# A change to a kernel

A Trainium2 kernel in raw Bass. Each change is traced through the code before it is run; then its result is given, and at the end why.

## The inputs

From the reference program:

~~~python
D_MODEL = 1024
BATCH = 1
SEQ = 256
DEPTH = 2
GRID_W = 64
CTX_LEN = 256
HEAD_DIM = 64
ATT_WIDTH = D_MODEL // 2
ML_WIDTH = D_MODEL // 4
POOL_WIDTH = D_MODEL - ATT_WIDTH - ML_WIDTH
MIX_WIDTH = ATT_WIDTH + ML_WIDTH + POOL_WIDTH
ATT_HEADS = ATT_WIDTH // HEAD_DIM
ATT_KV_HEADS = ATT_HEADS // 4
KV_WIDTH = ATT_KV_HEADS * HEAD_DIM
ML_HEADS = ML_WIDTH // HEAD_DIM
POOL_WINDOWS = (2, 4, 8, 16)
POOL_GROUPS = len(POOL_WINDOWS)
POOL_GROUP_DIM = POOL_WIDTH // POOL_GROUPS
N_GATES = 4 * ML_HEADS
IN_SPLITS = (ATT_WIDTH, KV_WIDTH, KV_WIDTH, ML_WIDTH, ML_WIDTH, ML_WIDTH, ML_WIDTH, N_GATES, POOL_WIDTH)
IN_WIDTH = sum(IN_SPLITS)
IN_OFFSETS = tuple(int(o) for o in np.cumsum(IN_SPLITS)[:-1])
D_FF = -(-8 * D_MODEL // (3 * 256)) * 256
Q_BLOCK = 128
CHUNK = 128
ROPE_THETA = 10000.0
EPS = 1e-6
F32 = jnp.float32
DEPTH_2 = 1
NORM_EPS = 1e-6
D_FF_2 = 2816
ATTN_HEAD_DIM = 64
ATTN_HEADS_PER_GROUP = 4
ATTN_GROUPS = ((128, 1), (512, 4), (2048, 16))
def setup_inputs(seed=0):
    out = dict(first_inputs(seed))
    for name, value in second_inputs(seed + 1).items():
        if name != "x":
            out[name + "_2"] = value
    return out
def setup_inputs(seed=0):
    import zlib
    import numpy as np
    out = dict(_drawn_inputs(seed))
    spreads = {}
    factors = {'q_norm': 8.0,
     'k_norm': 8.0,
     'ml_norm': 7.679,
     'gate_bias_2': 4.885,
     'rwkv_w2_2': 8.0,
     'rwkv_a0_2': 4.299,
     'rwkv_a2_2': 4.651,
     'rwkv_k_k_2': 5.367,
     'rwkv_k_a_2': 3.812,
     'rwkv_ln_w_2': 4.188,
     'rwkv_ln_b_2': 8.0,
     'ffn2_norm_2': 3.095}
    for name, (base, spread) in spreads.items():
        noise = np.random.default_rng([zlib.crc32(name.encode()), seed]).standard_normal(out[name].shape)
        drawn = base * np.exp(spread * noise) if base else spread * noise
        out[name] = jnp.asarray(drawn.astype(out[name].dtype))
    for name, factor in factors.items():
        out[name] = (out[name] * factor).astype(out[name].dtype)
    return out
~~~

## The kernel

This version passes the check below. Parts that the changes do not touch are left out, as marked.

~~~python
from contextlib import ExitStack
import numpy as np
import concourse.bass as bass
from concourse import mybir
F32 = mybir.dt.float32
F32R = mybir.dt.float32r
ALU = mybir.AluOpType
ACT = mybir.ActivationFunctionType
AX = mybir.AxisListType.X
P = 128
D = 1024
KT = D // P
T = 256
TA = 2 * T
# ... lines 15 to 28 left out
UNIT = 2048
# ... lines 30 to 32 left out
AQ, MQ, MO, MK, AK, FM_TILES = 0, 4, 6, 8, 10, 11
# ... lines 34 to 37 left out
def constant_table():
# ... lines 39 to 81 left out
    band = np.zeros((T, 4, T))
    for g, w in enumerate(POOL_WINDOWS):
        lo, hi = np.maximum(t - w // 2, 0), np.minimum(t + w // 2, T)
        s = t[:, None]
        band[:, g] = ((s >= lo) & (s < hi)) / (hi - lo).astype(f32)[None] - (s == t[None])
# ... lines 87 to 95 stand in the diff
    s, t = i[:, None] % CHUNK, np.arange(CHUNK)[None]
    c["gram"] = np.concatenate([s <= t, s < t, s <= t, s < t], 1) * 1.0
    c["eye64"] = (s == t) * 1.0
    lev, levT = [], []
    for l in range(LEVELS):
        b = 1 << l
        low = (s // (2 * b) == t // (2 * b)) & (s % (2 * b) >= b) & (t % (2 * b) < b)
        lev.append(low)
# ... lines 104 to 111 left out
    at, out = 0, {}
# ... lines 113 to 116 left out
CONSTS = constant_table()
COMMON = ("ident", "ones", "blockones", "fold")
BLOCK1 = ("rot1", "cos1", "sin1", "tri0", "tri1", "band", "sel")
BLOCK2 = tuple(k for k in CONSTS if k not in COMMON + BLOCK1)
CONST_AT, COMMON_N = column_map([(k, CONSTS[k].shape[1]) for k in COMMON])
# ... lines 122 to 141 left out
for _l in range(DEPTH):
# ... lines 143 to 153 left out
FM_ORDER = [(MK, True), (MQ, False), (AQ, False), (AQ + 2, False), (AK, True), (MO, False)]
FILL_FROM = 2
# ... lines 156 to 158 left out
    for i, (tile, full) in list(enumerate(FM_ORDER))[FILL_FROM:]:
# ... lines 160 to 180 left out
UNITS, FIRST_OF_KIND = [], {}
# ... lines 182 to 194 left out
for _i in range(ADA_FIRST):
    load_next("ada0", _i)
for _l in range(DEPTH):
    load_all(f"tma{_l}")
    for _i in range(FILL_FROM):
        load_next(f"fm{_l}", _i)
    for _n in range(-1, STEPS):
        for _x, (_p, _i) in enumerate(FILL_UNITS):
# ... lines 203 to 209 left out
        for _i in range(_f):
# ... lines 211 to 214 left out
        for _i in range(len(COLUMNS[f"down{_l}_{_x}"])):
# ... lines 216 to 220 left out
for _n, _, _ in PHASES[[n for n, _, _ in PHASES].index("up2_0"):]:
# ... lines 222 to 225 left out
GROUPS, FIRST_GROUP = [], {}
def groups(name, n, banks, act, dve, at=None):
    FIRST_GROUP[name] = len(GROUPS)
    for x in range(n):
        bank = (GROUPS[-1][0] + GROUPS[-1][1]) % 4 if GROUPS else 0
        bank += -bank % banks
        GROUPS.append((bank % 4 if at is None else at[x % len(at)], banks, act, dve))
def ffn_groups(r):
    n = TA if r == 0 else T
    for x, f in enumerate(FFN_PARTS[r]):
        groups(f"up{r}_{x}", f, 2 * n // 512, 1, 1)
        groups(f"down{r}_{x}", KT, 1, 0, 1)
FILL_BANKS = (5, 6)
for _l in range(DEPTH):
# ... lines 240 to 246 stand in the diff
ffn_groups(2)
for _i in range(6):
    groups(f"qk_{_i}", 1, 1, 1 - _i % 2, _i % 2)
FIRST_GROUP["qk"] = FIRST_GROUP["qk_0"]
groups("v", 2, 2, 1, 1)
groups("rkv", 14, 1, 1, 1, (0, 1))
groups("attn_up", 4, 1, 0, 1)
groups("rwkv_out", 4, 1, 0, 1)
groups("w_o", KT, 1, 0, 1)
ffn_groups(3)
ACT_EMPTIED = np.cumsum([g[2] for g in GROUPS]).tolist()
DVE_EMPTIED = np.cumsum([g[3] for g in GROUPS]).tolist()
BEFORE = [max([x for x in range(g) if GROUPS[x][0] < GROUPS[g][0] + GROUPS[g][1] and GROUPS[g][0] < GROUPS[x][0] + GROUPS[x][1]],
              default=None) for g in range(len(GROUPS))]
# ... lines 261 to 266 left out
for _u in SPLIT_UNITS:
    _n, _i = UNITS[_u][:2]
# ... lines 269 to 280 left out
    elif _n[:2] == "fm":
        _l = int(_n[2])
        _end = max(fill_group(_l, x) for x, p in enumerate(FILL[_l]) if p[:2] == ("fm", _i))
    elif _n[:3] == "tmb":
        _l = int(_n[3])
# ... lines 286 to 295 left out
for _s, _u in enumerate(SPLIT_UNITS):
    _n, _i = UNITS[_u][:2]
# ... lines 298 to 311 left out
class Chain:
    def __init__(self, eng, sem):
        self.eng, self.sem, self.n = eng, sem, 0
    def __call__(self, ins):
        ins.then_inc(self.sem, 1)
        self.n += 1
        self.eng.wait_ge(self.sem, self.n)
def build(nc, dram, out):
    ctx = ExitStack()
    with ctx:
        def sb(name, *shape):
            return ctx.enter_context(nc.sbuf_tensor(name, [P, *shape], F32))
        def sem(name):
# ... lines 325 to 330 stand in the diff
        scl = [sb(f"scl{x}", 2, KT, 2) for x in range(DEPTH)]
        eps_col = sb("eps_col", 4)
        late_gain, late_root = sb("late_gain", KT), sb("late_root", KT)
        AREA = 37888
        W_N = W_SLOTS * 2 * UNIT
        FIXED = AREA - 3 * TA - TA - 2 * TA
        PROJ, TM_AT = W_N, W_N + FM_TILES * TA
        H_IN = TM_AT + 4 * TM
        FREE = H_IN + 2 * KT * TA
# ... lines 340 to 346 left out
        assert FREE + 8096 <= AREA - 2 * TA and HIDDEN + 2 * FT * T <= FIXED and FREE2 + 3072 + 1824 <= FIXED
        def over(name, at, shape, dtype=F32R):
            with ExitStack() as room:
                if at:
                    room.enter_context(nc.sbuf_tensor(f"below_{name}", [P, at], F32))
                return room.enter_context(nc.sbuf_tensor(name, [P, *shape], dtype))
# ... lines 353 to 358 stand in the diff
        hidden_both = over("hidden_both", HIDDEN, [max(FFN_PARTS[0]), 2, TA])
        hidden_lat = over("hidden_lat", HIDDEN, [FT, 2, T])
        h_mix = over("h_mix", H_MIX, [KT, 2, T])
        attn = over("attn", ATTN, [2, 2, T])
        y_out = over("y_out", H_MIX, [KT, 2, T])
        merged = over("merged", FREE2, [KT, 2, T])
        work = sb("work", AREA)
        ps = ctx.enter_context(nc.psum_tensor("ps", [P, 8, 512], F32))
        def K(name):
            at, n = CONST_AT[name]
            return const[:, at:at + n]
        def C(name, j=0, n=1, rows=slice(0, P)):
            at, _ = PAR_AT[name]
            return par[rows, at + j:at + j + n]
# ... lines 373 to 383 left out
        proj = work[:, PROJ:TM_AT].rearrange("p (m t) -> p m t", t=TA)
        tm = work[:, TM_AT:H_IN].rearrange("p (k c) -> p k c", c=TM)
        par_in, const_in, first_in, x_in, second_in, lora2_in = (sem(f"{x}_in") for x in ("par", "const", "first", "x", "second", "lora2"))
        loaded = [sem(f"loaded{j}") for j in range(RING)]
        raw_done, unit_done = sem("raw_done"), sem("unit_done")
        w_high, w_low = sem("w_high"), sem("w_low")
        group_done, act_emptied, dve_emptied = sem("group_done"), sem("act_emptied"), sem("dve_emptied")
        chains = {e: sem(f"{e}_chain") for e in ("act", "dve", "pool")}
        stored = sem("stored")
# ... lines 393 to 406 left out
        def raw_unit(eng, x):
            u = RAW_UNITS[x]
            eng.wait_ge(loaded[u % RING], 16 * (u // RING + 1))
            return ring[:, u % RING, :]
        split_upto = {"act": 0, "dve": 0}
        def act_split(act, upto):
            while split_upto["act"] < min(upto, len(SPLIT_UNITS)):
# ... lines 414 to 417 left out
                if HAD[s] is not None:
                    kind, count = RELEASE[HAD[s]]
                    act.wait_ge(group_done if kind == "group" else unit_done, count)
                act.activation(slots[SLOT[s]][:, 0, 0:cols], ring[:, u % RING, 0:cols], ACT.Copy).then_inc(w_high, 1)
                split_upto["act"] += 1
        def dve_split(dve, upto):
            while split_upto["dve"] < min(upto, len(SPLIT_UNITS)):
# ... lines 425 to 428 left out
                dve.tensor_tensor(slots[SLOT[s]][:, 1, 0:cols], ring[:, u % RING, 0:cols], slots[SLOT[s]][:, 0, 0:cols],
                                  ALU.subtract).then_inc(w_low, 1)
# ... lines 431 to 433 left out
        def pe_group(pe, g):
            if (b := BEFORE[g]) is not None:
                if ACT_EMPTIED[b]:
                    pe.wait_ge(act_emptied, ACT_EMPTIED[b])
                if DVE_EMPTIED[b]:
                    pe.wait_ge(dve_emptied, DVE_EMPTIED[b])
# ... lines 440 to 448 left out
        def pe_residual(pe, phase, h, c0, n, kt, norm=None, order=None):
            s0, g0 = FIRST_OF_KIND[phase], FIRST_GROUP[phase]
            order = order or list(range(kt))
            for m in range(KT):
                bank = pe_group(pe, g0 + m)
                for x, k in enumerate(order):
# ... lines 455 to 459 left out
                    if x == kt - 1:
                        mm.then_inc(group_done, 1)
# ... lines 462 to 465 left out
        def dve_residual(dve, phase, c0, n, gates, norm=None):
            s0, g0 = FIRST_OF_KIND[phase], FIRST_GROUP[phase]
            kt = FFN_PARTS[int(phase[4])][int(phase[6])] if phase[:4] == "down" else KT
            for m in range(KT):
                dve_split(dve, s0 + ((m + 1) * kt - 1) // TPU + 1 + AHEAD)
                bank = GROUPS[g0 + m][0]
                dve.wait_ge(group_done, g0 + m + 1)
# ... lines 473 to 480 left out
                ins.then_inc(dve_emptied, 1)
# ... lines 482 to 485 left out
        def act_residual(act, phase, c0, n, norm=None):
            s0, g0 = FIRST_OF_KIND[phase], FIRST_GROUP[phase]
            kt = FFN_PARTS[int(phase[4])][int(phase[6])] if phase[:4] == "down" else KT
            for m in range(KT):
                act_split(act, s0 + ((m + 1) * kt - 1) // TPU + 1 + AHEAD)
                if norm is not None:
                    if m == KT - 1 and norm not in LATE:
                        act_root_ready(act)
                    act.wait_ge(dve_emptied, DVE_EMPTIED[g0 + m])
                    act_square(act, norm, m)
                    if norm in LATE:
                        act.activation(h_lat[:, m, 0, :], xT[:, m, T:TA], ACT.Copy, scale=gain_of(norm, m)).then_inc(h_high, 1)
        norm_sq, norm_add, norm_sum, norm_rt, norm_x = (sem(f"norm_{x}") for x in ("sq", "add", "sum", "rt", "x"))
        h_high, h_low = sem("h_high"), sem("h_low")
        x_ready = sem("x_ready")
# ... lines 501 to 524 left out
        def pe_square_sum(pe, m):
            pe.wait_ge(norm_sq, m + 1)
            pe.matmul(ps[:, 5, :], K("ones"), square[:, square_at(0, m), :], start=(m == 0), stop=(m == KT - 1)).then_inc(norm_sum, 1)
        def pe_square_sums(pe, r):
# ... lines 529 to 532 left out
            pe.matmul(ps[:, 5, 0:n], K("ones"), square[:, square_at(r, KT - 1), 0:n], start=False, stop=True).then_inc(norm_sum, 1)
# ... lines 534 to 545 left out
        def dve_norm(dve, r, dst, scale, low=None, before=None):
# ... lines 547 to 552 left out
            def low_part(m):
                h, shift = low
                for x, (lo, hi) in enumerate(norm_pieces(r)):
                    dve.wait_ge(h_high, H_DONE[r] + m * per + x + 1)
                    src, high, o = dst(m, lo, hi), h[:, m, 0, lo:hi], h[:, m, 1, lo:hi]
# ... lines 558 to 589 left out
        def dve_late_low(dve, norm, m):
            dve.wait_ge(h_high, H_DONE[LATE[norm]] + m + 1)
            dve.scalar_tensor_tensor(out=h_lat[:, m, 1, :], in0=xT[:, m, T:TA], scalar=gain_of(norm, m), in1=h_lat[:, m, 0, :],
                                     op0=ALU.mult, op1=ALU.subtract).then_inc(h_low, 1)
        late_v, late_rt, up_scaled = sem("late_v"), sem("late_rt"), sem("up_scaled")
# ... lines 595 to 629 left out
        h_gated = sem("h_gated")
        def hidden_done(r, x, f):
            return sum(FT for y in range(r)) + sum(FFN_PARTS[r][:x]) + f
        def pe_ffn(pe, r, norm, next_norm):
            hidden, h, n, c0 = ffn_operands(r)
            for x, f in enumerate(FFN_PARTS[r]):
                up = f"up{r}_{x}"
                for i in range(f):
# ... lines 638 to 648 left out
                    mm.then_inc(group_done, 1)
# ... lines 650 to 664 left out
        def act_ffn(act, r, next_norm):
            _, _, n, c0 = ffn_operands(r)
            for x, f in enumerate(FFN_PARTS[r]):
                up = f"up{r}_{x}"
                for i in range(f):
                    g = FIRST_GROUP[up] + i
                    act_split(act, FIRST_OF_KIND[up] + i + 1 + AHEAD)
                    act.wait_ge(group_done, g + 1)
# ... lines 673 to 686 left out
        def dve_ffn(dve, r, gates, next_norm):
            hidden, _, n, c0 = ffn_operands(r)
            for x, f in enumerate(FFN_PARTS[r]):
                up = f"up{r}_{x}"
                for i in range(f):
# ... lines 692 to 694 left out
                    if x and i == 0:
                        dve.wait_ge(group_done, g + 1)
                    if r >= 2:
                        if i == 0:
                            dve_late_root(dve, {2: 4, 3: 7}[r])
                        dve.wait_ge(group_done, g + 1)
# ... lines 701 to 704 left out
                    dve.tensor_tensor(t, t, up_banks(g, n)[1], ALU.mult).then_inc(dve_emptied, 1)
                    dve.wait_ge(dve_emptied, DVE_EMPTIED[g])
                    link(dve.tensor_copy(hidden[:, i, 0, :], t))
                    dve.tensor_tensor(hidden[:, i, 1, :], t, hidden[:, i, 0, :], ALU.subtract).then_inc(h_gated, 1)
# ... lines 709 to 711 left out
        cond_ready, ada_rows, ada_cols = (sem(f"ada_{x}") for x in ("cond", "rows", "cols"))
# ... lines 713 to 720 left out
            mm.then_inc(raw_done, 1)
        def ada_row(x):
            return (stage_buf if x < ADA_UNITS else square)[:, x % 2, 0:ADA_COLS]
# ... lines 724 to 730 stand in the diff
            act.activation(ada_row(x), ps[:, bank, 0:ADA_COLS], ACT.Copy).then_inc(ada_rows, 1)
        def pe_ada(pe):
            pe.wait_ge(cond_ready, 2)
# ... lines 734 to 771 left out
        p_in = [sem(f"p_in{b}") for b in range(2)]
        p_acc, p_taken = sem("p_acc"), sem("p_taken")
# ... lines 774 to 819 left out
        def unit_tokens(layer, full):
            return (0, TA) if full or layer < DEPTH - 1 else (T, T)
        def fm_out(layer, i, m):
            _, n = unit_tokens(layer, FM_ORDER[i][1])
            bank = GROUPS[FIRST_GROUP[f"fm{layer}_{i}"]][0]
            return ps[:, bank + m, 0:n] if n == TA else ps[:, bank, m * n:(m + 1) * n]
        def pe_project(pe, layer):
# ... lines 827 to 839 left out
            mm.then_inc(group_done, 1)
            for i, (tile, full) in enumerate(FM_ORDER[:FILL_FROM]):
                c0, n = unit_tokens(layer, full)
                s = FIRST_OF_KIND[f"fm{layer}"] + i
                pe_group(pe, FIRST_GROUP[f"fm{layer}_{i}"])
                pe_weights(pe, s)
                for m in range(2):
                    for k in range(KT):
                        mm = weight_tile(pe, fm_out(layer, i, m), s, (m * KT + k) * P, P, h_in[:, k, 0, c0:c0 + n],
# ... lines 849 to 851 left out
                mm.then_inc(group_done, 1)
            if layer == DEPTH - 1:
                pe.wait_ge(ml_abs, layer + 1)
                for x in range(EARLY[1] - 1):
                    pe_fill(pe, layer, x)
            pe_gate_columns(pe, layer)
# ... lines 858 to 863 stand in the diff
            eng.wait_ge(group_done, g + 1)
            bank = GROUPS[g][0] + 2 * me
            half = tm[:, 2 * me:2 * me + 2, :]
            copy(half[:, :, MG:AV], ps[:, bank:bank + 2, MG - 4:AV - 4])
            for tt in range(2):
                ins = copy(half[:, tt, MV:MG].rearrange("p (h c) -> p h c", h=4)[:, :, 0:HD],
                           ps[:, bank + tt, 0:4 * HD].rearrange("p (h c) -> p h c", h=4))
            ins.then_inc(mine, 1)
            split(eng, s0 + 2 + (me == 0))
            gate_rows(eng, layer)
# ... lines 874 to 887 stand in the diff
            return FIRST_OF_KIND[f"fm{layer}"] + FILL_FROM + sum(fill_split_step(layer, x) <= step for x in range(len(FILL_UNITS)))
        def pe_fill(pe, layer, x):
            phase, i, m, k0, k1, at, done = FILL[layer][x]
            s, g = FIRST_OF_KIND[f"{phase}{layer}"] + i, fill_group(layer, x)
            bank = GROUPS[g][0]
# ... lines 893 to 895 left out
            for k in range(k0, k1):
                if phase == "fm":
                    c0, n = unit_tokens(layer, FM_ORDER[i][1])
# ... lines 899 to 904 left out
            if done:
                mm.then_inc(group_done, 1)
# ... lines 907 to 910 left out
        def act_fill_pieces(act, layer, pieces):
            for x in pieces:
# ... lines 913 to 916 left out
                act.wait_ge(group_done, g + 1)
# ... lines 918 to 931 left out
        qk_ss, qk_rot, qk_r, qk_rt, qk_kb, qk_bc, qk_k = (sem(f"qk_{x}") for x in ("ss", "rot", "r", "rt", "kb", "bc", "k"))
# ... lines 933 to 955 left out
        def pe_qk_tile(pe, layer, step):
# ... lines 957 to 962 left out
            pe.matmul(ps[:, 4, 0:T], rot_gain[x // 4], proj[:, tile, T:TA], start=True, stop=True).then_inc(qk_rot, 1)
# ... lines 964 to 1006 left out
        def dve_keys(dve, layer):
            dve.wait_ge(qk_bc, layer + 1)
            dve.wait_ge(qk_r, 5 * layer + 5)
            dve.tensor_tensor(proj[:, AK, :], proj[:, AK, :], ps[:, 4, :], ALU.mult).then_inc(qk_k, 1)
        at_s, at_max, at_exp, at_p, at_t, at_pt, at_o, at_high, at_out = (
            sem(f"at_{x}") for x in ("scores", "max", "exp", "probs", "turned", "probsT", "o", "high", "out"))
# ... lines 1013 to 1018 left out
        def pe_attention(pe, layer):
# ... lines 1020 to 1023 left out
            for i in range(n + 2):
                if i == 1:
                    pe.wait_ge(pl_low, layer + 1)
                if i < n:
                    if i >= 2:
                        pe.wait_ge(at_exp, base + 2 * i - 2)
                    for x in (2 * i, 2 * i + 1):
                        qt, j, b, nk = units[x]
                        pe.matmul(ps[:, score_bank(x), 0:nk], proj[64 * b:64 * b + 64, AQ + j, qt * P:(qt + 1) * P],
                                  proj[64 * b:64 * b + 64, AK, 0:nk], start=True, stop=True).then_inc(at_s, 1)
# ... lines 1034 to 1059 left out
        def act_attention(act, layer):
            units, base = attention_units(layer), AT_BASE[layer]
            n = len(units)
            for i in range(n + 5):
# ... lines 1064 to 1074 left out
                if 2 <= i < n + 2:
# ... lines 1076 to 1080 left out
                    act.activation(probsT[x % 4][:, 0:nk], ps[:, 6 + x % 2, 0:nk], ACT.Copy).then_inc(at_pt, 1)
                if i >= 5 and units[i - 5][2] == 1:
# ... lines 1083 to 1085 left out
                    act.activation(mix[:, j, 0, qt * P:(qt + 1) * P], ps[:, (x // 2) % 2, 0:P], ACT.Copy).then_inc(at_high, 1)
        def dve_attention(dve, layer):
            units, base = attention_units(layer), AT_BASE[layer]
            n = len(units)
            for i in range(n + 6):
# ... lines 1091 to 1108 left out
                if i >= 6 and units[i - 6][2] == 1:
# ... lines 1110 to 1112 left out
                    dve.tensor_tensor(mix[:, j, 1, qt * P:(qt + 1) * P], ps[:, (x // 2) % 2, 0:P],
                                      mix[:, j, 0, qt * P:(qt + 1) * P], ALU.subtract).then_inc(at_out, 1)
        pl_mean, pl_in, pl_y, pl_high, pl_low = (sem(f"pl_{x}") for x in ("mean", "in", "y", "high", "low"))
# ... lines 1116 to 1149 left out
        def dve_pool_mix(dve, layer):
            c0, n = unit_tokens(layer, False)
            dve.wait_ge(pl_high, layer + 1)
            for g in range(2):
                ins = dve.scalar_tensor_tensor(out=mix[:, 6 + g, 1, c0:c0 + n], in0=ps[:, 5 + g, 0:n],
                                               scalar=C(f"pool_scale{layer}", g), in1=mix[:, 6 + g, 0, c0:c0 + n],
                                               op0=ALU.mult, op1=ALU.subtract)
            ins.then_inc(pl_low, 1)
        ml_t, ml_abs, ml_ln, ml_rows, ml_cols, ml_enm = (
            sem(f"ml_{x}") for x in ("gates_t", "abs", "ln", "rows", "cols", "enm"))
        ml_nb, ml_nbs, ml_s, ml_z, ml_e, ml_ez, ml_p, ml_num, ml_h = (
            sem(f"ml_{x}") for x in ("nb", "nb_sb", "s", "z", "e", "masked", "p", "num", "h"))
        ml_sq, ml_hn, ml_hT = (sem(f"ml_{x}") for x in ("sq", "hn", "hT"))
        ml_cols_taken = sem("ml_cols_taken")
        ma = Area(2 * 2 * UNIT, W_N)
        pbuf = ma(8 * TA).rearrange("p (s d t) -> p s d t", s=4, d=2)
        hsum = pbuf[:, 0].rearrange("p d (t h v) -> p (d t) h v", h=4, v=64)
        vones = tm[:, :, MV:MG].rearrange("p t (h c) -> p t h c", h=4)
        ma = Area(FREE, AREA - 2 * TA)
# ... lines 1169 to 1175 stand in the diff
        qk_sq, qk_scale = ma(TA), ma(40).rearrange("p (m t b) -> p m t b", t=4, b=2)
        rot_gain = [ma(P) for _ in range(2)]
        gated, pooled = nb[:, 0], nb[:, 1]
        probs = [ebuf[:, b, d] for b in range(2) for d in range(2)]
        probsT = [hnum[:, d].rearrange("p t h v -> p (t h v)")[:, b * TA:(b + 1) * TA] for d in range(2) for b in range(2)]
        at_small = proj[:, MK + 1, 0:4 * 64].rearrange("p (k n) -> p k n", k=4)
        key_rows = proj[:, MQ].rearrange("p (r d) -> p r d", d=HD)
# ... lines 1183 to 1195 left out
        def pe_gate_rows(pe, layer):
            pe.wait_ge(act_emptied, ACT_EMPTIED[FIRST_GROUP[f"tma{layer}"]])
            pe.wait_ge(dve_emptied, DVE_EMPTIED[FIRST_GROUP[f"tma{layer}"]])
# ... lines 1199 to 1202 left out
        def pe_gate_columns(pe, layer):
            pe.wait_ge(ml_rows, layer + 1)
            for k, row in enumerate((ml_pre[:, 0:4:2, :], ml_b)):
                for d in range(2):
                    for tt in range(4):
                        mm = pe.transpose(ps[:, 4, 4 * ((k * 2 + d) * 4 + tt):4 * ((k * 2 + d) * 4 + tt) + 4],
                                          row[:, d, tt * P:(tt + 1) * P], K("ident")[0:4, 0:4])
            mm.then_inc(ml_cols, 1)
        def pe_mlstm(pe, layer):
            c0, _ = unit_tokens(layer, False)
            def running_max(h, d):
                n = 2 * (4 * layer + h) + d
                if h >= 2:
                    pe.wait_ge(qk_r, 5 * layer + 2 * (h - 1))
                if h or d:
# ... lines 1218 to 1224 stand in the diff
                pe.wait_ge(ml_p, 4 * hh + 4)
                if h >= 1:
                    pe.wait_ge(ml_h, hh)
# ... lines 1228 to 1236 left out
            pe.wait_ge(first_in, 16)
# ... lines 1238 to 1240 left out
            for h in range(4):
                hh = 4 * layer + h
                b = 64 * (h % 2)
                for s in range(4):
# ... lines 1245 to 1252 stand in the diff
                    if layer == 0 and step:
                        pe_ada_fold(pe, ADA_FIRST + step - 1)
                    pe_qk_sums_of(pe, layer, step)
# ... lines 1256 to 1269 left out
        def pe_readout(pe, layer):
            pe.wait_ge(ml_hn, layer + 1)
            for tt in ml_tiles(layer):
                for f in range(2):
                    mm = pe.transpose(ps[:, f, tt * P:(tt + 1) * P],
# ... lines 1275 to 1280 stand in the diff
        def act_mlstm(act, layer):
            c0, n = unit_tokens(layer, False)
# ... lines 1283 to 1287 left out
            def take_running_max(h, d):
# ... lines 1289 to 1292 left out
                act.activation(nb[:, h % 2, d, :], ps[:, 4, 0:TA], ACT.Copy).then_inc(ml_nbs, 1)
# ... lines 1294 to 1296 left out
            for h in range(4):
                for s in range(4):
                    for d in range(2):
                        lo, hi = ml_range(s, d, c0)
# ... lines 1301 to 1306 stand in the diff
                    if s in (1, 2) and h < 3:
                        take_running_max(h + 1, s - 1)
                    if step >= 1:
                        act_fill(act, layer, step - 1)
                    act_split(act, fill_upto(layer, step))
            act.wait_ge(act_emptied, ACT_EMPTIED[max(fill_group(layer, x) for x, p in enumerate(FILL[layer])
                                                     if p[0] == "fm" and FM_ORDER[p[1]][0] == MO)])
            act.activation(proj[:, MO:MO + 2, c0:TA], proj[:, MO:MO + 2, c0:TA], ACT.Sigmoid).then_inc(ml_sig, 1)
# ... lines 1315 to 1327 left out
        def act_readout_high(act, layer):
            c0, _ = unit_tokens(layer, False)
            act.wait_ge(ml_mixed, layer + 1)
            act.activation(mix[:, 4:6, 0, c0:TA], gated[:, :, c0:TA], ACT.Copy).then_inc(ml_high, 1)
        ml_hsum, ml_sig, ml_ss, ml_rt, ml_mixed, ml_high = (sem(f"ml_{x}") for x in ("hsum", "sig", "ss", "rt", "mixed", "high"))
        def pool_mlstm(pool, layer):
            c0, _ = unit_tokens(layer, False)
            for h in range(4):
                for s in range(4):
                    for d in range(2):
# ... lines 1338 to 1340 left out
                        if lo <= s * P < hi:
                            diag = ebuf[:, s % 2, d, s * P:(s + 1) * P]
                            pool.tensor_tensor(diag, diag, K(f"tri{d}"), ALU.mult).then_inc(ml_ez, 1)
# ... lines 1344 to 1349 stand in the diff
            link(ins)
            lf, li = ml_pre[:, 1:4:2, :], ml_pre[:, 0:4:2, :]
            dve.scalar_tensor_tensor(out=ml_e1, in0=lf, scalar=-1.0, in1=lf, op0=ALU.mult, op1=ALU.max).then_inc(ml_abs, 1)
            dve_split(dve, FIRST_OF_KIND[f"fm{layer}"] + FILL_FROM + 1)
            dve.wait_ge(ml_ln, layer + 1)
            link(dve.scalar_tensor_tensor(out=lf, in0=lf, scalar=0.0, in1=ml_e1, op0=ALU.min, op1=ALU.subtract))
            z = ml_zero
            B, Dr, M = ml_b, li, ml_max
            def scans(dst, a, b, op):
                dve.tensor_tensor_scan(dst[:, 0, :], a[:, 0, :], b[:, 0, :], 0.0, op, op)
                link(dve.tensor_tensor_scan(dst[:, 1, 0:T][:, ::-1], a[:, 1, 0:T][:, ::-1], b[:, 1, 0:T][:, ::-1], 0.0, op, op))
                link(dve.tensor_tensor_scan(dst[:, 1, T:TA][:, ::-1], a[:, 1, T:TA][:, ::-1], b[:, 1, T:TA][:, ::-1],
                                            dst[:, 1, 0:1], op, op))
# ... lines 1363 to 1370 stand in the diff
            dve.tensor_copy(cols[:, 0].rearrange("p d t h -> p (d t h)"), ps[:, 4, 0:32]).then_inc(ml_cols_taken, 1)
            dve.wait_ge(ml_cols_taken, layer + 1)
            t0 = ml_tiles(layer)[0]
            dve.wait_ge(first_in, 16)
# ... lines 1375 to 1396 left out
            copy = lambda o, i: dve.tensor_copy(o, i)
# ... lines 1398 to 1402 left out
            for n in range(16):
# ... lines 1404 to 1407 left out
                dve.wait_ge(ml_s, m + 1)
                if s == 0 and h >= 1:
                    dve.wait_ge(ml_num, hh)
                for d in range(2):
                    lo, hi = ml_range(s, d, c0)
                    dve.wait_ge(ml_e, 2 * m + d + 1)
                    if lo <= s * P < hi:
                        ez += 1
                        dve.wait_ge(ml_ez, ez)
# ... lines 1417 to 1422 stand in the diff
                dve.wait_ge(ml_p, m + 1)
                if s == 1 and h >= 1:
                    outputs(h - 1)
# ... lines 1426 to 1480 left out
        def two_tiles(pe, phase, i, h, norm=None, late=None):
# ... lines 1482 to 1493 left out
            mm.then_inc(group_done, 1)
        sr_rot, sr_cos, sr_out = (sem(f"sr_{x}") for x in ("rot", "cos", "out"))
        two = lambda v: v.rearrange("p (m t) -> p m t", t=T)
        def pe_qkv(pe):
# ... lines 1498 to 1503 left out
            for c in range(2):
# ... lines 1505 to 1517 left out
                mm.then_inc(group_done, 1)
                if c == 0:
                    pe_rope(pe, 5)
        def qk_emptied(eng, i):
            g = FIRST_GROUP["qk"] + i
            if GROUPS[g][2]:
                eng.wait_ge(act_emptied, ACT_EMPTIED[g])
            else:
                eng.wait_ge(dve_emptied, DVE_EMPTIED[g])
# ... lines 1527 to 1532 left out
        def pool_rope(pool):
            for i in range(6):
# ... lines 1535 to 1537 left out
                pool.tensor_tensor(two(s_cos[i % 2]), qkT[:, 2 * i:2 * i + 2, :],
                                   K("cos2").unsqueeze(1).broadcast_to([P, 2, T]), ALU.mult).then_inc(sr_cos, 1)
# ... lines 1540 to 1545 left out
        def evacuate_qkv(eng, copy, mine, split, me, rope=None):
            for i in range(6):
                g = FIRST_GROUP["qk"] + i
                split(eng, FIRST_OF_KIND["qk"] + i + 1 + AHEAD)
                if GROUPS[g][2 + me]:
                    eng.wait_ge(group_done, g + 1)
                    copy(qkT[:, 2 * i:2 * i + 2, :], ps[:, GROUPS[g][0], :].rearrange("p (m t) -> p m t", t=T)).then_inc(mine, 1)
                if rope and i == 2:
                    eng.wait_ge(second_in, 16)
                if rope and i >= 2:
                    rope(eng, i - 2)
            for c in range(2):
# ... lines 1558 to 1561 left out
                eng.wait_ge(group_done, g + 1)
                copy(vtm[:, me, c * 384:(c + 1) * 384], ps[:, GROUPS[g][0] + me, 0:384]).then_inc(mine, 1)
# ... lines 1564 to 1566 left out
        def dve_rkv(dve, i):
# ... lines 1568 to 1577 left out
            ins.then_inc(dve_emptied, 1)
            dve.wait_ge(dve_emptied, DVE_EMPTIED[g])
        def act_rkv(act, i):
            g = FIRST_GROUP["rkv"] + i
            n = min(2, R_TILES - RKV_ORDER[i])
            act.wait_ge(group_done, g + 1)
            if i >= 2:
                act.wait_ge(dve_emptied, DVE_EMPTIED[g - 2])
            act.activation(e_z[i % 2][:, 0:n, :], ps[:, GROUPS[g][0], 0:n * T].rearrange("p (m t) -> p m t", t=T), ACT.Copy)\
                .then_inc(act_emptied, 1)
        def act_lora_in(act):
            act.wait_ge(dve_emptied, DVE_EMPTIED[FIRST_GROUP["rkv"] + RKV_ORDER.index(RL + 2)])
# ... lines 1590 to 1592 left out
        lora_ready = sem("lora_ready")
        S_UNITS = [(qt, hh) for qt in range(2) for hh in range(4)]
        s_max = sem("s_max")
# ... lines 1596 to 1600 left out
        def pe_dilated(pe, step):
# ... lines 1602 to 1623 left out
            if 3 <= step < len(S_UNITS) + 3:
# ... lines 1625 to 1628 left out
                if x == 0:
                    g = FIRST_GROUP["v"] + 1
                    pe.wait_ge(act_emptied, ACT_EMPTIED[g])
                    pe.wait_ge(dve_emptied, DVE_EMPTIED[g])
# ... lines 1633 to 1655 left out
        def dve_dilated(dve, step):
            if step < len(S_UNITS):
# ... lines 1658 to 1661 left out
                dve.tensor_tensor(s_masked[:, 0:w], s_scores(w), K(f"see{S_UNITS[step][0]}"), ALU.add).then_inc(s_max, 1)
# ... lines 1663 to 1672 left out
        def dve_dilated_out(dve):
            dve.wait_ge(at_o, SB + len(S_UNITS))
            high, low = (attn[:, :, x, :].rearrange("p m (q t) -> p q m t", q=2) for x in range(2))
            o = ps[:, 3, :].rearrange("p (q m t) -> p q m t", q=2, m=2)
            link(dve.tensor_copy(high, o))
            dve.tensor_tensor(low, o, high, ALU.subtract).then_inc(attn_done, 1)
        attn_done = sem("attn_done")
# ... lines 1680 to 1693 left out
        def act_second(act):
            first = FIRST_OF_KIND["rkv"]
            for x in range(RKV_LAST + 1):
                act_split(act, min(first + x + 1 + AHEAD, first + RKV_LAST + 1))
                act_dilated(act, x)
                if x == len(S_UNITS):
# ... lines 1700 to 1702 left out
                    act.wait_ge(dve_emptied, DVE_EMPTIED[FIRST_GROUP["rkv"] + 1])
# ... lines 1704 to 1740 left out
        (rw_kk, rw_ss, rw_mx, rw_rt, rw_lora, rw_sig, rw_ka, rw_log, rw_exp, rw_rk, rw_bon, rw_ops, rw_bonus) = (
            sem(f"rw_{x}") for x in ("kk", "ss", "mx", "rt", "lora", "sig", "ka", "log", "exp", "rk", "bon", "ops", "bonus"))
        (rw_tr, rw_taken, rw_gram, rw_gm, rw_aab, rw_T0, rw_X, rw_P, rw_Pc, rw_U, rw_T, rw_f, rw_fc, rw_z, rw_zc) = (
            sem(f"rw_{x}") for x in ("turned", "taken", "gram", "masked", "aab", "t_0", "x", "p", "p_sb", "tp", "t", "f",
                                     "f_sb", "z", "z_sb"))
        (rs_u, rs_U, rs_s, rs_st, rs_y, gn_y, gn_c, gn_sq, gn_ss, gn_rt, gn_n, gn_gate, gn_t, gn_out, gn_high, gn_done) = (
            sem(f"rs_{x}") for x in ("u", "u_sb", "s", "state", "y", "y_sb", "centred", "sq", "ss", "rt", "normed", "gate",
# ... lines 1748 to 1788 left out
        def pe_lora(pe, g, x):
# ... lines 1790 to 1793 left out
            rows = slice(64 * x, 64 * x + 64)
# ... lines 1795 to 1802 left out
        def pe_turn(pe, g):
# ... lines 1804 to 1814 left out
            for tt in range(2):
                if tt:
                    pe.wait_ge(rw_taken, 4 * g + 3)
                for q in range(4 * tt, 4 * tt + 4):
# ... lines 1819 to 1821 left out
                    for p in range(2):
                        c = 2 * tt + p
                        rows = slice(64 * p, 64 * p + 64)
# ... lines 1825 to 1840 left out
        def pe_level_p(pe, g, l):
# ... lines 1842 to 1844 left out
            for half in range(2):
# ... lines 1846 to 1848 left out
                for q in range(4 * half, 4 * half + 4):
                    for p in range(2):
                        rows = slice(64 * p, 64 * p + 64)
# ... lines 1852 to 1854 left out
        def pe_level_u(pe, g, l):
            if l == 0:
                pe.wait_ge(rw_taken, 4 * g + 4)
            for half in range(2):
                n = (g * (LEVELS - 1) + l) * 2 + half
                pe.wait_ge(rw_Pc, n + 1)
                for q in range(4 * half, 4 * half + 4):
                    o = (q % 4) * 128
                    for p in range(2):
                        rows = slice(64 * p, 64 * p + 64)
# ... lines 1865 to 1870 left out
        def pe_values(pe, g):
            if g:
                pe.wait_ge(gn_out, g)
            for q in range(8):
                for p in range(2):
                    rows = slice(64 * p, 64 * p + 64)
# ... lines 1877 to 1879 left out
        def pe_solved(pe, g):
            pe.wait_ge(rw_T, (g + 1) * (LEVELS - 1) * 2)
            for q in range(8):
                tt, j, hb = unit_of(q)
                for p in range(2):
                    rows = slice(64 * p, 64 * p + 64)
# ... lines 1886 to 1889 left out
            for q in range(8):
                for p in range(2):
                    rows = slice(64 * p, 64 * p + 64)
# ... lines 1893 to 1895 left out
        def pe_scan_step(pe, g, c):
            tt, p = c // 2, c % 2
            rows = slice(64 * p, 64 * p + 64)
# ... lines 1899 to 2162 left out
        def dve_scan_values(dve, g, c):
            tt, p = c // 2, c % 2
            rows = slice(64 * p, 64 * p + 64)
# ... lines 2166 to 2198 left out
        def dve_output_low(dve, g):
            high, low = (y_out[:, 2 * g:2 * g + 2, x, :] for x in range(2))
# ... lines 2201 to 2470 left out
    return np.concatenate([tiles(x, w.shape[1]) for x in (w[:D // 2], w[D // 2:])], 0)
def layout(i):
# ... lines 2473 to 2475 left out
    for l in range(DEPTH):
# ... lines 2477 to 2481 left out
        fm = tiles(np.concatenate([mk, mq, aq, ak, np.zeros_like(ak), mo], 1), P)
# ... lines 2483 to 2506 left out
    def put(name, v, rows=slice(0, P)):
        at, n = PAR_AT[name]
# ... lines 2509 to 2547 left out
~~~

## The check

Each version is built for the chip and then run in the instruction-level simulator with its race detector on. The run must end, and the outputs must be finite and agree with the reference within bounds. A version can fail by a data race, a semaphore race, a deadlock, NaN or inf, wrong values, a read of memory that it has not written, or a refusal by the build. The simulator fills memory that was never written with NaN and refuses most reads of bytes that still belong to an earlier tile. The race detector takes semaphore waits and drains, with what follows from them, as order. Queue order serves between TensorE's matmuls and transposes, except in the row-tile case below; on another engine it does not order a compute instruction's write after an earlier compute instruction's read, whatever the distance. It also counts as data races, when nothing orders them, two engines on one PSUM bank and 32-partition quadrant, reads included; two matmuls from different row tiles of one tiling mode into one bank and quadrant; and two Pool instructions in which different Q7 cores both read or both write the same 16 partitions, the cores being counted from each operand's start partition. A wait on an engine's compute instruction covers its earlier compute instructions. Most reads of SBUF or PSUM bytes last written under another tensor's name are refused, padding included.

## Change 1, to the kernel above

~~~diff
--- before.py
+++ after.py
@@ -87,9 +87,9 @@
     c["band"] = band.reshape(2, P, 4, T).transpose(1, 0, 2, 3).reshape(P, -1)
     sel = np.zeros((P, 4, P))
     for h in range(4):
-        sel[h, h] = 1
+        sel[h, h] = sel[32 + h, h] = 1
     c["sel"] = sel.reshape(P, -1)
-    fold = np.zeros((P, 2))
+    fold = np.zeros((P, 8))
     for j in range(4):
         fold[32 * j, 0] = fold[32 * j + 1, 1] = 1
     c["fold"] = fold
@@ -240,7 +240,7 @@
     groups(f"tma{_l}", 1, 4, 1, 1)
     for _i, (_tile, _full) in enumerate(FM_ORDER[:FILL_FROM]):
         _banks = 2 * (TA if _full else tokens_of(_l)) // 512
-        groups(f"fm{_l}_{_i}", 1, _banks, int(_banks == 2), 1)
+        groups(f"fm{_l}_{_i}", 1, _banks, 1, 1)
     groups(f"fill{_l}", sum(p[-1] for p in FILL[_l]), 1, 1, 0, FILL_BANKS)
     groups(f"out{_l}", KT, 1, 0, 1)
     ffn_groups(_l)
@@ -325,6 +325,9 @@
             return ctx.enter_context(nc.semaphore(name))
         xT = sb("xT", KT, TA)
         ring = sb("ring", RING, UNIT)
+        with ExitStack() as room:
+            room.enter_context(nc.sbuf_tensor("below_sel", [P, CONST_AT["sel"][0]], F32))
+            sel = room.enter_context(nc.sbuf_tensor("sel", [P, 4, P], F32R))
         const = sb("const", CONST_N)
         par = sb("par", PAR_N)
         mod = [sb(f"mod{x}", 48, 2) for x in range(DEPTH)]
@@ -353,6 +356,9 @@
         REST = FREE2 + 3 * D
         slots = [over(f"W{x}", x * 2 * UNIT if x < W_SLOTS else REST, [2, UNIT]) for x in range(W_SLOTS + 1)]
         h_in = over("h_in", H_IN, [KT, 2, TA])
+        proj_part = over("proj_part", PROJ, [FM_TILES, TA])
+        ml_part = over("ml_part", 2 * 2 * UNIT + 4 * TA, [2, 2, TA])
+        ml_neg = over("ml_neg", FREE + 12 * TA, [2, TA])
         mix = over("mix", H_IN, [KT, 2, TA])
         h_both = over("h_both", H_FFN, [KT, 2, TA])
         h_lat = over("h_lat", H_FFN, [KT, 2, T])
@@ -724,7 +730,7 @@
         def ada_fold(pe, x, i):
             for m in range(2):
                 at = ADA_FOLD + 4 * i + 2 * m
-                mm = pe.matmul(ps[:, 7, at:at + 2], ada_row(x)[:, m * P:(m + 1) * P], K("fold"), start=True, stop=True)
+                mm = pe.matmul(ps[:, 7, at:at + 2], ada_row(x)[:, m * P:(m + 1) * P], K("fold")[:, 0:2], start=True, stop=True)
             return mm
         def take_ada(act, x, bank):
             act.wait_ge(raw_done, x + 1)
@@ -858,6 +864,22 @@
             last = FIRST_GROUP[f"fill{layer}"] - 1
             pe.wait_ge(act_emptied, ACT_EMPTIED[last])
             pe.wait_ge(dve_emptied, DVE_EMPTIED[last])
+        mq_high, mq_low = sem("mq_high"), sem("mq_low")
+        by_segment = lambda v: v.rearrange("p (s t) -> p s t", t=T)
+        def beside(tile, c0, n):
+            return ml_part[:, int(tile == MK), c0 // T:(c0 + n) // T, 0:T]
+        def act_second_heads(act, layer):
+            act.wait_ge(ml_s, 16 * layer + 8)
+            for tile, full in FM_ORDER[:FILL_FROM]:
+                c0, n = unit_tokens(layer, full)
+                act.activation(beside(tile, c0, n), by_segment(proj[:, tile + 1, c0:c0 + n]), ACT.Copy).then_inc(mq_high, 1)
+        def dve_second_heads(dve, layer):
+            for i, (tile, full) in enumerate(FM_ORDER[:FILL_FROM]):
+                c0, n = unit_tokens(layer, full)
+                dve.wait_ge(mq_high, 4 * layer + 2 + i + 1)
+                ins = dve.tensor_tensor(by_segment(proj_part[:, tile + 1, c0:c0 + n]), by_segment(proj[:, tile + 1, c0:c0 + n]),
+                                        beside(tile, c0, n), ALU.subtract)
+            ins.then_inc(mq_low, 1)
         def evacuate_project(eng, copy, mine, split, layer, me, gate_rows):
             s0, g = FIRST_OF_KIND[f"fm{layer}"], FIRST_GROUP[f"tma{layer}"]
             split(eng, s0 + 1)
@@ -874,14 +896,14 @@
             for i, (tile, full) in enumerate(FM_ORDER[:FILL_FROM]):
                 c0, n = unit_tokens(layer, full)
                 g = FIRST_GROUP[f"fm{layer}_{i}"]
-                if GROUPS[g][1] == 2:
+                high = proj_part[:, tile, c0:c0 + n]
+                if me == 0:
                     eng.wait_ge(group_done, g + 1)
-                    copy(proj[:, tile + me, c0:c0 + n], fm_out(layer, i, me)).then_inc(mine, 1)
-                elif GROUPS[g][2 + me]:
-                    eng.wait_ge(group_done, g + 1)
-                    for m in range(2):
-                        ins = copy(proj[:, tile + m, c0:c0 + n], fm_out(layer, i, m))
-                    ins.then_inc(mine, 1)
+                    copy(proj[:, tile + 1, c0:c0 + n], fm_out(layer, i, 1)).then_inc(mine, 1)
+                    eng.activation(high, fm_out(layer, i, 0), ACT.Copy).then_inc(mq_high, 1)
+                else:
+                    eng.wait_ge(mq_high, 4 * layer + i + 1)
+                    eng.tensor_tensor(beside(tile, c0, n), by_segment(fm_out(layer, i, 0)), by_segment(high), ALU.subtract).then_inc(mine, 1)
             if me == 0:
                 split(eng, s0 + 4)
         def fill_upto(layer, step):
@@ -1169,7 +1191,7 @@
         nb = ma(2 * 2 * TA).rearrange("p (b d t) -> p b d t", b=2, d=2)
         ebuf = ma(4 * TA).rearrange("p (b d t) -> p b d t", b=2, d=2)
         hnum = ma(4 * TA).rearrange("p (d t h v) -> p d t h v", d=2, h=4, v=64)
-        ml_neg = ma(2 * TA)[0:4].rearrange("p (d t) -> p d t", d=2)
+        ma(2 * TA)
         cols = ma(64).rearrange("p (k d t h) -> p k d t h", k=2, d=2, t=4)
         hden = ma(3 * 2 * 4).rearrange("p (k d t) -> p k d t", k=3, d=2)
         hss = ma(2 * 16).rearrange("p (k n) -> p k n", k=2)
@@ -1218,7 +1240,7 @@
                     pe.wait_ge(ml_nbs, n)
                 else:
                     pe.wait_ge(ml_cols_taken, layer + 1)
-                pe.matmul(ps[:, 4, 0:TA], K("sel")[0:4, h * P:(h + 1) * P], ml_neg[:, d, :], start=True, stop=True)\
+                pe.matmul(ps[:, 4, 0:TA], sel[0:36, h, :], ml_neg[0:36, d, :], start=True, stop=True)\
                     .then_inc(ml_nb, 1)
             def sums(h):
                 hh = 4 * layer + h
@@ -1245,8 +1267,15 @@
                     n = 4 * hh + s
                     if n >= 2 + 16 * layer:
                         pe.wait_ge(ml_p, n - 1)
-                    pe.matmul(ps[:, n % 2, c0:TA], proj[b:b + 64, MK + h // 2, s * P:(s + 1) * P],
-                              proj[b:b + 64, MQ + h // 2, c0:TA], start=True, stop=True).then_inc(ml_s, 1)
+                    if (h, s) == (2, 0):
+                        pe.wait_ge(mq_low, layer + 1)
+                    o, rows = by_segment(ps[:, n % 2, c0:TA]), slice(b, b + 64)
+                    k = [proj_part[rows, MK + h // 2, s * P:(s + 1) * P], beside(MK, s // 2 * T, T)[rows, 0, s % 2 * P:(s % 2 + 1) * P]]
+                    q = [by_segment(proj_part[rows, MQ + h // 2, c0:TA]), beside(MQ, c0, TA - c0)[rows]]
+                    high, low = (0, 1) if h < 2 else (1, 0)
+                    pe.matmul(o, k[high], q[high], start=True, stop=False)
+                    pe.matmul(o, k[high], q[low], start=False, stop=False)
+                    pe.matmul(o, k[low], q[high], start=False, stop=True).then_inc(ml_s, 1)
                     if s in (1, 2) and h < 3:
                         running_max(h + 1, s - 1)
                     step = 4 * h + s
@@ -1275,6 +1304,9 @@
                                       hsum[:, tt, 2 * f:2 * f + 2, :].rearrange("p h v -> p (h v)"), K("ident"))
             mm.then_inc(ml_hT, 1)
         def act_gate_rows(act, layer):
+            if layer == 0:
+                act.wait_ge(first_in, 16)
+                act.activation(sel[0:36], K("sel")[0:36].rearrange("p (h c) -> p h c", h=4), ACT.Copy)
             act.wait_ge(ml_abs, layer + 1)
             alink(act.activation(ml_e1, ml_e1, ACT.Exp, scale=-1.0))
             act.activation(ml_e1, ml_e1, ACT.Ln, bias=1.0).then_inc(ml_ln, 1)
@@ -1301,6 +1333,8 @@
                         m = 8 * (4 * layer + h) + 2 * s + d
                         act.wait_ge(ml_z, m + 1)
                         act.activation(ebuf[:, s % 2, d, lo:hi], ebuf[:, s % 2, d, lo:hi], ACT.Exp).then_inc(ml_e, 1)
+                    if (h, s) == (2, 0):
+                        act_second_heads(act, layer)
                     step = 4 * h + s
                     if layer == 0 and step >= 1:
                         take_ada(act, ADA_FIRST + step - 1, 7)
@@ -1344,6 +1378,7 @@
         def dve_gate_rows(dve, layer):
             dve.memset(vones[:, :, :, 64:65], 1.0)
             dve.memset(ml_zero, 0.0)
+            dve.memset(ml_neg[0:32].bitcast(F32), 0.0)
             dve.wait_ge(ml_t, layer + 1)
             for ty in range(4):
                 ins = dve.tensor_scalar(ml_pre[:, ty, :], ps[0:4, 4 + ty, :], C(f"b_gates{layer}", ty, 1, slice(0, 4)), None, ALU.add)
@@ -1363,8 +1398,10 @@
             scans(B, lf, z.unsqueeze(1).broadcast_to([4, 2, TA]), ALU.add)
             link(dve.tensor_tensor(Dr, li, B, ALU.subtract))
             scans(M, Dr, Dr, ALU.max)
-            dve.tensor_scalar(ml_neg, M, -1.0, None, ALU.mult)
+            dve.tensor_scalar(ml_neg[0:4], M, -1.0, None, ALU.mult)
             dve.tensor_tensor(B, B, M, ALU.add).then_inc(ml_rows, 1)
+            dve.wait_ge(ml_rows, layer + 1)
+            dve.scalar_tensor_tensor(out=ml_neg[32:36], in0=M, scalar=-1.0, in1=ml_neg[0:4], op0=ALU.mult, op1=ALU.subtract)
         def dve_mlstm(dve, layer):
             c0, _ = unit_tokens(layer, False)
             dve.wait_ge(ml_enm, layer + 1)
@@ -1417,6 +1454,8 @@
                     ins = dve.scalar_tensor_tensor(out=pbuf[:, s, d, lo:hi], in0=ps[:, m % 2, lo:hi], scalar=0.125,
                                                    in1=ebuf[:, s % 2, d, lo:hi], op0=ALU.mult, op1=ALU.mult)
                 ins.then_inc(ml_p, 1)
+                if n == 7:
+                    dve_second_heads(dve, layer)
                 if n in QK_STEPS:
                     dve_qk_tile(dve, layer, n)
                 dve_split(dve, fill_upto(layer, n))
~~~

### Trace

1. Hunks in order.
   - `sel` gains ones at rows 32+h, and `fold` grows from 2 to 8 columns.
   - Both `fm` groups now count one ACT and one DVE emptying.
   - F32R tensor `sel` is laid over `const`.
   - `proj_part`, `ml_part` and `ml_neg` are laid over `work`.
   - `ada_fold` slices `fold` to two columns.
   - New `mq_high`, `mq_low`, `beside` and the two `second_heads` helpers.
   - The evacuation of MK and MQ is rewritten.
   - The old `ml_neg` area is kept as a gap.
   - `running_max` contracts 36 rows, and the scores become three matmuls in banks 0 and 1.
   - ACT rounds `sel` in layer 0.
   - ACT and DVE call the second-head helpers at (2,0) and n = 7.
   - DVE zeroes `ml_neg[0:32]` and writes residual rows 32 to 35.

2. Does `sel` sit exactly on K("sel")? The blocks named before it are 128-column matrices, 256-column tables and the 2048-column band. `fold` at 8 columns is 32 bytes, so the prefix `below_sel` is a multiple of 32 bytes. `K("fold")[:, 0:2]` keeps the old operand, and the six added columns cost 24 bytes per partition. ACT waits `first_in` 16 before the in-place copy, and it reads bytes last written as `const`. The DMA that fills the block is in left-out lines. Offsets agree.

3. Who orders PE's read of `sel[0:36]` after ACT? The first `running_max` waits `ml_cols_taken`. DVE increments that after `ml_enm`, whose producer is left out. Independently, DVE waited `ml_ln`, which ACT increments after the `sel` copy, and a wait covers earlier ACT instructions. Closed by `dve.wait_ge(ml_ln, layer + 1)`.

4. `ml_neg` lies at FREE + 12*TA. In the area, `nb`, `ebuf` and `hnum` take 4*TA each, so the gap `ma(2 * TA)` is the same 1024 columns. Rows 0..31 are zeroed, rows 0..3 are then overwritten with -M rounded, and rows 32..35 receive -M minus that. All 36 rows read are written under `ml_neg`. The memset and later write are separated by `link(ins)`. The residual reads rows 0..3 after `dve.wait_ge(ml_rows, layer + 1)`. Its two SBUF inputs, M and `ml_neg[0:4]`, both start in quadrant 0, so the Vector page's two-quadrant hang does not arise. The residual carries no increment, but `ml_cols_taken` comes later on DVE and covers it. The sum of rows h and 32+h restores -M closely. Rows 4..31 multiply zeros by zeros, so no NaN enters.

5. Evacuation, layer 0, MK (i=0): ACT waits `group_done`, copies m=1 with `mine`, then writes `high` with `mq_high` = 1. DVE waits 1, then reads PSUM m=0 and writes `beside`. MQ gives 2. Layer 1 counts: 4*1+1 = 5 and 6, after `second_heads` made 3 and 4. Does layer 1 MQ collide, with both halves in one bank? DVE starts only after ACT's `high` finished, and ACT's m=1 read is earlier still. No shared-bank overlap.

6. Is `high` covered for PE? Its increment is `mq_high`, later than ACT's `mine`, so `act_emptied` alone would miss it. PE also waits `dve_emptied` for the last fm group, and DVE waited `mq_high`. Covered. Group counts: each engine increments `mine` once per group, matching `groups(..., 1, 1)`.

7. Does `ml_part` overlap live `pbuf`? `pbuf` starts at 8192, and `ml_part` at 8192 + 2048 = 10240, that is `pbuf[2]` and `pbuf[3]`. `beside` uses only columns 0:256 of each 512. For s = 2 and 3, direction 0 needs t >= 256. The reverse scans visit 255..0 and then 511..256, so a source in 256..511 serves only queries in 256..511. `ml_range` itself is left out, but these are the needed ranges. The used halves stay disjoint.

8. The same bytes belong to weight slot 2, columns 8192..12288. Could DVE write MK's residual while PE reads `fm` unit 1 there? DVE's write follows unit 0's group only. The slot table and release table are left out. A plain rotation, if `tma` takes two units, would put fm unit 0 in slot 2 and unit 1 in slot 0, which is safe; unit 1 in slot 2 would race. This remains open.

9. Scores shapes, layer 0: `o` is [128, 2, 256], `proj_part` moving is [64, 2, 256], and `beside` is [64, 2, 256] with segment stride 512. Layer 1, c0 = 256: one segment, `ml_part[:, 0, 1:2, 0:256]`. Key s = 3: segment 1, columns 128..255. Flags are start on the first matmul and stop on the third, one 512-column bank. The row tile changes from 0 to 64 between h=0 and h=1, but n=4 still waits `ml_p` 3, hence n=2's matmuls in bank 0 are complete. Products high·high, high·low and low·high keep the value near fp32.

10. Heads 2 and 3 swap roles: `beside` holds the high part, `proj_part[tile+1]` the low part, and `(1, 0)` selects that. ACT waits `ml_s` 8 (layer 0), so PE has finished heads 0 and 1 before `beside` is overwritten. Layer 1 waits 24. DVE waits 3 then 4, so ACT's read of `proj[tile+1]` precedes the in-place subtraction. PE waits `mq_low` 1 before n = 8. ACT's own RAW on `proj[tile+1]` is ordered through PE's wait on `act_emptied` and then `ml_s`.

11. Can DVE at n = 7 and ACT at (2,0) deadlock? ACT first needs `ml_z` for head 2, s = 0. Its running maxima were issued by PE at n = 5 and 6, before scores n = 7, which DVE already passed. `ebuf[0]` was freed by `ml_p` of n = 6. ACT's step 7 takes fill 6, and DVE's splits through n = 6 precede. The producer of `ml_z` is left out, but nothing printed makes it need DVE after n = 7. ACT's `ml_s` 8 is also met. PE may stall on a DVE split in step 7 without holding ACT's path. No cycle in the printed lines.

12. Evacuation order: ACT needs `ml_abs`, which DVE increments before waiting `ml_ln`, and ACT then reaches the fm copies. DVE's wait on `mq_high` comes after its gate rows. No cycle.

13. The printed lines give matching counts, shapes, names and orders. The riskiest new access is DVE's write of MK's low part into slot 2's bytes. For that overlap, `eng.wait_ge(mq_high, 4 * layer + i + 1)` puts the write after fm unit 0's matmuls, which closes it if that unit or an earlier one is slot 2's last tenant. A pass is forecast, with a data race there as the main residual risk.

Verdict before the run: it passes the check (chance of passing: 73 in 100).

### Result

The version passed the check.

## Why change 1 passed

A near version failed with a data race:

~~~text
RaceCondition: Single-core race (core 0)
WRITE(proj_low) without proper synchronization with prior op READ(ml_neg) which is DVE instruction #66, but this WRITE is only synchronized with DVE instructions through #65.
Prior Instruction I-16029 : DVE TensorScalarPtr wait:S[ml_rows]>=1 out=[dt.float32r@ml_neg_set+32768:[[1024, 4], [1, 1024]]] in=[dt.float32@work_set+31824:[[37888, 4], [1, 1024]], -1, dt.float32r@ml_neg_set:[[1024, 4], [1, 1024]]] op0=AluOpType.mult reverse0=False op1=AluOpType.subtract reverse1=False apply_transpose=False is_tensor_scalar_addr=False is_scalar_tensor_tensor=True is_tensor_tensor_scan=False negate_second_output=False 
[cut]
~~~

From that version to this one (the hunks that bear on the fault; 6 others are left out):

~~~diff
--- before.py
+++ after.py
@@ -357,6 +357,6 @@
         slots = [over(f"W{x}", x * 2 * UNIT if x < W_SLOTS else REST, [2, UNIT]) for x in range(W_SLOTS + 1)]
         h_in = over("h_in", H_IN, [KT, 2, TA])
-        proj_high = over("proj_high", PROJ, [FM_TILES, TA])
-        proj_low = over("proj_low", FIXED, [4, TA])
+        proj_part = over("proj_part", PROJ, [FM_TILES, TA])
+        ml_part = over("ml_part", 2 * 2 * UNIT + 4 * TA, [2, 2, TA])
         ml_neg = over("ml_neg", FREE + 12 * TA, [2, TA])
         mix = over("mix", H_IN, [KT, 2, TA])
@@ -865,7 +865,20 @@
             pe.wait_ge(act_emptied, ACT_EMPTIED[last])
             pe.wait_ge(dve_emptied, DVE_EMPTIED[last])
-        mq_high = sem("mq_high")
-        def low_of(tile):
-            return tile - MQ if tile < MO else 2 + tile - MK
+        mq_high, mq_low = sem("mq_high"), sem("mq_low")
+        by_segment = lambda v: v.rearrange("p (s t) -> p s t", t=T)
+        def beside(tile, c0, n):
+            return ml_part[:, int(tile == MK), c0 // T:(c0 + n) // T, 0:T]
+        def act_second_heads(act, layer):
+            act.wait_ge(ml_s, 16 * layer + 8)
+            for tile, full in FM_ORDER[:FILL_FROM]:
+                c0, n = unit_tokens(layer, full)
+                act.activation(beside(tile, c0, n), by_segment(proj[:, tile + 1, c0:c0 + n]), ACT.Copy).then_inc(mq_high, 1)
+        def dve_second_heads(dve, layer):
+            for i, (tile, full) in enumerate(FM_ORDER[:FILL_FROM]):
+                c0, n = unit_tokens(layer, full)
+                dve.wait_ge(mq_high, 4 * layer + 2 + i + 1)
+                ins = dve.tensor_tensor(by_segment(proj_part[:, tile + 1, c0:c0 + n]), by_segment(proj[:, tile + 1, c0:c0 + n]),
+                                        beside(tile, c0, n), ALU.subtract)
+            ins.then_inc(mq_low, 1)
         def evacuate_project(eng, copy, mine, split, layer, me, gate_rows):
             s0, g = FIRST_OF_KIND[f"fm{layer}"], FIRST_GROUP[f"tma{layer}"]
@@ -884,14 +897,12 @@
                 c0, n = unit_tokens(layer, full)
                 g = FIRST_GROUP[f"fm{layer}_{i}"]
-                for m in range(2):
-                    high = proj_high[:, tile + m, c0:c0 + n]
-                    if me == 0:
-                        eng.wait_ge(group_done, g + 1)
-                        eng.activation(high, fm_out(layer, i, m), ACT.Copy).then_inc(mq_high, 1)
-                    else:
-                        eng.wait_ge(mq_high, 4 * layer + 2 * i + m + 1)
-                        ins = eng.tensor_tensor(proj_low[:, low_of(tile) + m, c0:c0 + n], fm_out(layer, i, m), high, ALU.subtract)
-                if me:
-                    ins.then_inc(dve_emptied, 1)
+                high = proj_part[:, tile, c0:c0 + n]
+                if me == 0:
+                    eng.wait_ge(group_done, g + 1)
+                    copy(proj[:, tile + 1, c0:c0 + n], fm_out(layer, i, 1)).then_inc(mine, 1)
+                    eng.activation(high, fm_out(layer, i, 0), ACT.Copy).then_inc(mq_high, 1)
+                else:
+                    eng.wait_ge(mq_high, 4 * layer + i + 1)
+                    eng.tensor_tensor(beside(tile, c0, n), by_segment(fm_out(layer, i, 0)), by_segment(high), ALU.subtract).then_inc(mine, 1)
             if me == 0:
                 split(eng, s0 + 4)
~~~

The change could most easily break where the low parts of MK and MQ are parked, because `work` is full of live data. `ml_part = over("ml_part", 2 * 2 * UNIT + 4 * TA, [2, 2, TA])` puts them at columns 10240 to 12288, the bytes of `pbuf[:, 2]` and `pbuf[:, 3]`. `beside` takes only `0:T` of each 512 columns, and for s = 2 and 3 the scores need only t from 256 up.

The near version used `over("proj_low", FIXED, [4, TA])`. FIXED is 37888 - 3072 = 34816, so it covered 34816 to 36864. The message sets a proj_low write against the read of `ml_neg` by I-16029, the `scalar_tensor_tensor` that makes rows 32 to 35. Its other input, at 31824 to 32848, lies below `proj_low`, so the shared bytes are those of `ml_neg`. The write is likely the `tensor_tensor` in `evacuate_project`. No wait covers DVE #66 before it, and by the checker's stated rule DVE queue order does not order a write after an earlier read. A wait alone would still have left `ml_neg` overwritten before `running_max` reads it (not run).

In this version that `tensor_tensor` writes `beside(tile, c0, n)`, whose columns lie below 12288, well below `ml_neg` at FREE + 6144.

On a chip. No chip run of this version is shown, and a pass in the simulator leaves that open.

The trace in hindsight. The forecast was right. Step 7 decided it: the low parts sit in `pbuf` quarters whose columns 0 to 255 stay unused. Recounted: 8192 + 2048 = 10240, `mq_high` 1 and 2 then 3 and 4 in layer 0, 5 and 6 in the layer 1 evacuation, `ml_s` 8 and 24. Step 4 covered who writes the 36 rows of `ml_neg`, but no step asked whether the next DVE write could land on them after the unwaited residual, which is the near version's fault. Step 8 rested on the left-out slot table; the pass settles it for the simulator. Steps 7 and 11 leaned on the left-out `ml_range` and `ml_z` producer, and step 2 on left-out DMA lines.

To carry over. When a change parks new data over a shared work area, compute its column range against every buffer still to be read, and check whether the last DVE read of those bytes has a wait before the new DVE write.
